# A change to a kernel

A Trainium2 kernel in raw Bass. Each change is traced through the code before it is run; then its result is given, and at the end why.

## The inputs

From the reference program:

~~~python
D_MODEL = 1024
BATCH = 1
SEQ = 512
DEPTH = 1
HEAD_DIM = 64
FOX_HEADS = 8
NSA_HEADS = 8
NSA_KV_HEADS = 2
CMP_BLOCK = 32
CMP_STRIDE = 16
CMP_HIDDEN = 256
SLC_BLOCK = 64
SLC_TOPK = 16
WINDOW = 512
Q_BLOCK = 128
N_GROUPS = 4
EXPERTS_PER_GROUP = 4
N_EXPERTS = N_GROUPS * EXPERTS_PER_GROUP
TOP_K_IN_GROUP = 2
D_EXPERT = 512
RMS_EPS = 1e-6
NEG_INF = -1e30
FORCE_SCORE = 1e4
FOX_W = FOX_HEADS * HEAD_DIM
NSA_W = NSA_HEADS * HEAD_DIM
NSA_KV_W = NSA_KV_HEADS * HEAD_DIM
IN_COLS = (FOX_W, FOX_W, FOX_W, FOX_HEADS,
           NSA_W, NSA_KV_W, NSA_KV_W, NSA_KV_W, NSA_KV_W, NSA_KV_W, NSA_KV_W, 3 * NSA_HEADS,
           D_MODEL, D_MODEL)
D_IN = sum(IN_COLS)
A_HEADS = 8
A_HEAD_DIM = 64
A_WIDTH = A_HEADS * A_HEAD_DIM
DECAY_LORA = 64
ICLR_LORA = 64
DECAY_SCALE = 0.6065306597
GN_EPS = 64e-5
B_HEADS = 8
QK_NOPE_DIM = 64
QK_ROPE_DIM = 32
V_HEAD_DIM = 64
Q_LORA_RANK = 256
KV_LORA_RANK = 128
B_WIDTH = B_HEADS * V_HEAD_DIM
ROPE_THETA = 10000.0
NORM_EPS = 1e-6
def setup_inputs(seed=0):
    out = dict(first_inputs(seed))
    for name, value in second_inputs(seed + 1).items():
        if name != "x":
            out[name + "_2"] = value
    return out
def setup_inputs(seed=0):
    import zlib
    import numpy as np
    out = dict(_drawn_inputs(seed))
    spreads = {}
    factors = {'fox_q_g': 6.794,
     'fox_k_g': 3.632,
     'nsa_q_g': 7.496,
     'nsa_k_g': 5.155,
     'b_router': 8.0,
     'b_gate_2': 23.002,
     'k_k_2': 47.704,
     'gn_bias_2': 57.281,
     'g_q_2': 8.0,
     'g_kv_2': 6.847,
     'w0_2': 3.307,
     'w_decay_up_2': 5.807,
     'w_iclr_up_2': 2.775,
     'k_a_2': 8.0,
     'gn_gain_2': 8.0}
    for name, (base, spread) in spreads.items():
        noise = np.random.default_rng([zlib.crc32(name.encode()), seed]).standard_normal(out[name].shape)
        drawn = base * np.exp(spread * noise) if base else spread * noise
        out[name] = __import__('jax').numpy.asarray(drawn.astype(out[name].dtype))
    for name, factor in factors.items():
        out[name] = (out[name] * factor).astype(out[name].dtype)
    return out
~~~

## The kernel

This version passes the check below. Parts that the changes do not touch are left out, as marked.

~~~python
from contextlib import ExitStack
import numpy as np
import concourse.bass as bass
from concourse import mybir
F32 = mybir.dt.float32
BF16 = mybir.dt.bfloat16
U32 = mybir.dt.uint32
I32 = mybir.dt.int32
ALU = mybir.AluOpType
ACT = mybir.ActivationFunctionType
AX = mybir.AxisListType
EPS = 1e-6
# ... lines 13 to 16 left out
def constants():
    p = np.arange(128)
    parts, off = [], {}
# ... lines 20 to 52 left out
class Eng:
    def __init__(self, eng, own):
        self.eng, self.own, self.n, self.seen = eng, own, 0, {}
    def wait_ge(self, sem, n):
        if self.seen.get(sem.name, 0) < n:
            self.eng.wait_ge(sem, n)
            self.seen[sem.name] = n
    def after(self):
# ... lines 61 to 69 left out
class Psum:
    def __init__(self, banks, rings, full, empty):
        self.banks, self.rings, self.sfull, self.sfree = banks, rings, full, empty
        self.at = {r: 0 for r in rings}
        self.uses = [0] * len(banks)
        self.table = {}
# ... lines 76 to 78 left out
        assert key not in self.table, key
# ... lines 80 to 84 left out
    def ap(self, key):
        return self.banks[self.table[key][0]]
    def full(self, key):
        return self.sfull[self.table[key][0]]
    def free(self, key):
        return self.sfree[self.table[key][0]]
    def filled(self, key):
        b, u = self.table[key]
        return self.sfull[b], u
    def drained(self, key):
        b, u = self.table[key]
        return self.sfree[b], u
class Weights:
    def __init__(self, slots, sems):
        self.slots, self.sems, self.count = slots, sems, [0] * len(slots)
        self.table, self.before, self.held, self.ends, self.n = {}, {}, {}, {}, 0
    def plan(self, name, k, cols, loads=1, ring=(0, 1, 2)):
        s = ring[self.n % len(ring)]
        self.n += 1
        self.count[s] += 16 * loads
        self.before[name], self.held[s] = self.held.get(s), name
        v = self.slots[s][:, 0:k * cols].rearrange("p (k n) -> p k n", n=cols)
        self.table[name] = (s, v, self.count[s])
    def ap(self, name):
        return self.table[name][1]
    def sem(self, name):
        return self.sems[self.table[name][0]]
    def loaded(self, name):
        return self.sem(name), self.table[name][2]
    def last(self, name, key):
        self.ends[name] = key
    def old(self, name):
        return self.ends[self.before[name]] if self.before[name] else None
class Hand:
    def __init__(self, sem):
        self.sem, self.n = sem, 0
# ... lines 121 to 123 left out
def weave(first, second, every=1):
# ... lines 125 to 138 left out
def pipe(items, *stages):
    for _ in steps(items, *stages):
        pass
def after_steps(n, g):
    for _ in range(n):
        yield 1
    yield from g
class Place:
    def __init__(self, t, n, at=0):
        self.t, self.n, self.at = t, n, at
# ... lines 149 to 162 left out
def flat(ap):
    return ap.rearrange("p a b -> p (a b)")
def wcols(w, c0, n, rows=1024):
    return w[0:rows, c0:c0 + n].rearrange("(k p) n -> p k n", p=128)
def build(nc, a, coff, out, xs_dram, ys_dram):
    with ExitStack() as ctx:
        sem = lambda name: ctx.enter_context(nc.semaphore(name))
        pt, vt, st, gt = nc.tensor, nc.vector, nc.scalar, nc.gpsimd
        pe = Eng(nc.tensor, sem("tensor_own"))
        ve = Eng(nc.vector, sem("vector_own"))
        ac = Eng(nc.scalar, sem("scalar_own"))
        po = Eng(nc.gpsimd, sem("gpsimd_own"))
        sy = Eng(nc.sync, sem("sync_own"))
        ncst = sum(v[1] for v in coff.values())
        sb = lambda name, shape, dt=F32: ctx.enter_context(nc.sbuf_tensor(name, shape, dt))
# ... lines 178 to 183 left out
        X = sb("X", [128, 4, 1024])
        HT = sb("HT", [128, 8, 512])
        NW = 3
        CAP, OV = 96, 10
# ... lines 188 to 193 left out
        SM = sb("SM", [128, 1024])
        ARN = 29050
        AR = sb("AR", [128, ARN])
        banks = [ctx.enter_context(nc.psum_tensor(f"pb{i}", [128, 512], F32))[:, :] for i in range(8)]
        P = Psum(banks, {"S": (0, 1, 2), "T": (3, 4, 5), "O": (6, 7)},
                 [sem(f"bank{i}_full") for i in range(8)], [sem(f"bank{i}_free") for i in range(8)])
        s_x = [sem(f"x{t}_loaded") for t in range(4)]
        s_const = sem("constants_loaded")
        s_rows = [sem(f"rows{i}_loaded") for i in range(2)]
# ... lines 203 to 219 left out
        s_bar = sem("stage_ends")
        s_x2 = sem("key_windows_copied")
        s_z = sem("zeros_written")
        s_win = sem("windows_ready")
        s_cmin = sem("compressed_scores_shifted")
# ... lines 225 to 230 stand in the diff
        s_slot = sem("slots_ready")
        s_oneh = sem("one_hots_ready")
        s_gath = [sem(f"tokens{i}_gathered") for i in range(3)]
# ... lines 234 to 268 left out
        s_mid = sem("middle_decays_ready")
        s_bg = [sem(f"gate_bias{i}_loaded") for i in range(2)]
# ... lines 271 to 280 left out
        s_out2 = sem("branch_rows_ready")
        s_added = sem("expert_rows_added")
        s_mix2 = sem("mixed_rows2_ready")
# ... lines 284 to 290 stand in the diff
        ALLT = range(4)
        mm = pt.matmul
        bar = {"n": 0}
        part = {}
        def barrier(e):
            e.eng.drain().then_inc(s_bar, 1)
            part[e.own.name] = part.get(e.own.name, 0) + 1
            e.wait_ge(s_bar, 4 * part[e.own.name])
# ... lines 299 to 307 left out
        def rstd_ac(m, y):
            ac.wait_ge(*mean_h.nxt())
            ac.chain(lambda: st.activation(y, m, ACT.Ln))
# ... lines 311 to 317 stand in the diff
        W.plan("nsa_c", 8, 256)
# ... lines 319 to 334 stand in the diff
                W.plan(("eu", step), 8, 512, 1, ering)
            if step > 0:
                W.plan(("ed", step - 1), 4, 1024, 1, ering)
        W.n = 0
        W.plan("latent", 8, 416)
        W.plan("uq", 2, 768)
        W.plan("ukv", 1, 1024)
        W.plan("z_b", 8, 512)
        W.plan("wa", 8, 128)
        W.plan("lora", 1, 512, 2)
        for name in ("rk", "rr", "rv", "z_a"):
            W.plan(name, 8, 512)
        for c in range(2):
            W.plan(("gate2", c, 1), 8, 512)
            W.plan(("up2", c, 1), 4, 512)
        for c in range(2):
            W.plan(("gate2", c, 0), 8, 512)
        W.plan("up2a", 4, 1024)
        W.plan(("w_o", 0), 8, 512)
        W.plan(("w_o", 1), 8, 512)
        def proj_pe(key, ring, lT, t, nk, w, c0, n):
            s = P.take(pe, ring, key)
            for k in range(nk):
                r = mm(s[:, 0:n], lT[:, k, t * 128:(t + 1) * 128], w[:, k, c0:c0 + n], start=k == 0, stop=k == nk - 1)
            r.then_inc(P.full(key), 1)
# ... lines 360 to 371 left out
        def start_sy():
            for t in ALLT:
                nc.sync.dma_start(X[:, t, :], a["x"][0, t * 128:(t + 1) * 128, :]).then_inc(s_x[t], 16)
# ... lines 375 to 377 left out
            nc.sync.dma_start(v[:, :, 0:8], wcols(w, 1536, 8)).then_inc(W.sem("gates"), 16)
            nc.sync.dma_start(v[:, :, 8:32], wcols(w, 2824, 24)).then_inc(W.sem("gates"), 16)
            sy.wait_ge(s_rowz, 1)
# ... lines 381 to 386 left out
        def start_po():
            po.wait_ge(s_rowz, 1)
# ... lines 389 to 398 left out
            gt.dma_start(ys_dram[OROW:2944, :].rearrange("(b p) d -> p b d", p=128),
                         AR[:, 22016:23040].unsqueeze(1).to_broadcast([128, 11, 1024])).then_inc(s_yz, 16)
            po.wait_ge(s_const, 16)
# ... lines 402 to 416 left out
            pe.wait_ge(*P.drained("columns"))
        def start_ac():
            both_tables()
# ... lines 420 to 429 stand in the diff
                c = slice(t, t + 1)
                st.activation(self.junk, X[:, t, :], ACT.Square, accum_out=self.ss[:, c]).then_inc(s_square, 1)
                rstd_ac(self.m[:, c], self.y[:, c])
            def scale_ve(self, t, stored=None):
# ... lines 434 to 436 left out
                if t > 1:
                    ve.wait_ge(*P.filled(("norm", self.tag, t - 2, 1)))
                    if stored is not None:
                        ve.wait_ge(stored, 16 * (t // 2))
                ve.after()
                vt.tensor_scalar(self.buf[:, t % 2, :], X[:, t, :], self.rs[:, c], None, ALU.mult).then_inc(s_xn, 1)
            def turn_pe(self, t):
# ... lines 444 to 449 left out
                    r.then_inc(P.full(("norm", self.tag, t, g)), 1)
            def turn_ve(self, t):
# ... lines 452 to 458 stand in the diff
            def turned(self, t, e):
                e.wait_ge(*P.drained(("norm", self.tag, t, 0)))
                e.wait_ge(*P.drained(("norm", self.tag, t, 1)))
        class HeadTurn:
            def __init__(self, scr, nh):
                self.sq = [scr.take(nh * 64) for _ in range(2)]
                self.u = [scr.take(512) for _ in range(2)]
                self.nh, self.twice = nh, 8 // nh
                self.sm = [small.take(nh) for _ in range(4)]
                self.na = self.nv = self.np = 0
# ... lines 469 to 472 left out
            def norm_ve(self, src, free, s, turned):
# ... lines 474 to 477 left out
                ve.chain(lambda: vt.reduce_sum(ss, q.rearrange("p (h d) -> p h d", d=64), AX.X))
                ve.after()
                rstd_ve(rs, ss, 64, m, y, s)
                if turned is not None:
                    ve.wait_ge(*P.filled(turned))
# ... lines 483 to 494 left out
            def turn_pe(self, tag):
                u = self.u[self.np % 2]
                self.np += 1
                turn4_pe(("turn", *tag), u, 4)
            def turn_ac(self, tag, dst, t, gcol):
                key = ("turn", *tag)
                ac.wait_ge(*P.filled(key))
                st.activation(dst[:, :, t * 128:(t + 1) * 128], P.ap(key).rearrange("p (h q) -> p h q", q=128),
                              ACT.Copy, scale=PT[:, gcol:gcol + 1]).then_inc(P.free(key), 1)
# ... lines 504 to 507 left out
        class AttendPairs:
            tags = ("fox", "slc", "win")
            def __init__(self, scr, place):
                self.sc = [scr.take(2, 512) for _ in range(3)]
                self.pT = [scr.take(2, 512) for _ in range(2)]
                self.R = scr.take(512)
                self.nm = {i: place.take(8) for i in order_i}
                self.rs = {i: place.take(8) for i in order_i}
                self.ri = [place.take(8) for _ in range(2)]
# ... lines 517 to 520 left out
            def steps_pe(self, tag, qT, kT, V):
                def score(x):
# ... lines 523 to 528 left out
                    for hp in range(2):
                        mm(s[hp][:, L - 128:L], identb[:, :], causb[:, :], start=False, stop=True,
                           skip_group_check=True).then_inc(P.full(("s", tag, n, hp)), 1)
                def turn(x):
# ... lines 533 to 562 left out
            def steps_ve(self, tag, bias, gate, fin):
# ... lines 564 to 572 left out
                def turn(x):
                    L, n = (x["i"] + 1) * 128, x["n"]
                    ve.wait_ge(*P.filled(("t", tag, n, 0)))
                    vt.tensor_copy(self.pT[n % 2][:, 0, 0:L], P.ap(("t", tag, n, 0))[:, 0:L]).then_inc(
                        P.free(("t", tag, n, 0)), 1)
# ... lines 578 to 594 left out
            def steps_ac(self, tag):
# ... lines 596 to 607 left out
                def turn(x):
                    L, n = (x["i"] + 1) * 128, x["n"]
                    ac.wait_ge(*P.filled(("t", tag, n, 1)))
                    st.copy(self.pT[n % 2][:, 1, 0:L], P.ap(("t", tag, n, 1))[:, 0:L]).then_inc(
                        P.free(("t", tag, n, 1)), 1)
# ... lines 613 to 625 left out
        class Attend:
            def __init__(self, scr, place):
                self.p = [scr.take(512) for _ in range(3)]
                self.pT = [scr.take(512) for _ in range(3)]
                self.nm = {i: place.take(8) for i in order_i}
                self.rs = {i: place.take(8) for i in order_i}
            def steps_pe(self, tag, qT, kT, V, kd):
                def score(x):
# ... lines 634 to 637 left out
                    mm(s[:, L - 128:L], nidentb[:, :], causb[:, :], start=False, stop=True,
                       skip_group_check=True).then_inc(P.full(("s", tag, n)), 1)
                def turn(x):
                    i, n = x["i"], x["n"]
                    pe.wait_ge(*P.drained(("s", tag, n)))
                    s = P.take(pe, "T", ("t", tag, n))
                    for j in range(i + 1):
                        r = pt.transpose(s[:, j * 128:(j + 1) * 128], self.p[n % 3][:, j * 128:(j + 1) * 128], ident)
                    r.then_inc(P.full(("t", tag, n)), 1)
# ... lines 647 to 656 left out
            def steps_ve(self, tag, before, fin):
# ... lines 658 to 665 left out
                def turn(x):
                    i, n = x["i"], x["n"]
                    L = (i + 1) * 128
                    ve.wait_ge(*P.filled(("t", tag, n)))
                    vt.tensor_copy(self.pT[n % 3][:, 0:L], P.ap(("t", tag, n))[:, 0:L]).then_inc(
                        P.free(("t", tag, n)), 1)
# ... lines 672 to 688 left out
        def divide_ve(dst, key, rs, ri, gate=None):
# ... lines 690 to 698 left out
        def turn4_pe(key, src, n, ring="T"):
            s = P.take(pe, ring, key)
            for j in range(n):
                r = pt.transpose(s[:, j * 128:(j + 1) * 128], src[:, j * 128:(j + 1) * 128], ident)
            r.then_inc(P.full(key), 1)
        def turn4_ac(key, dst, t, n):
            ac.wait_ge(*P.filled(key))
            st.activation(dst[:, 0:n, t * 128:(t + 1) * 128], P.ap(key)[:, 0:n * 128].rearrange(
                "p (k q) -> p k q", q=128), ACT.Copy).then_inc(P.free(key), 1)
        w1 = a["w_in"][0]
        ar = Place(AR, ARN)
        foT = ar.take(4, 512)
        noT = ar.take(4, 512)
        base1 = ar.at
# ... lines 713 to 716 left out
        scr = Place(AR, ARN, ar.at)
# ... lines 718 to 734 left out
        def norm1_ac():
            def scale(t):
                ac.wait_ge(s_x[t], 16)
                norm1.scale_ac(t)
            pipe(ALLT, scale, None, None, lambda t: fox_v_ac(t) if t < 2 else None)
        def norm1_ve():
            def scale(t):
                ve.wait_ge(s_x[t], 16)
                norm1.scale_ve(t)
# ... lines 744 to 786 left out
        def heads_pe(name, tag, n0):
# ... lines 788 to 790 left out
            def turn(t):
                pe.wait_ge(*P.drained((name, t)))
                ht8.turn_pe((tag, t))
# ... lines 794 to 800 left out
        def heads_ve(name, tag, before, s):
            for t in ALLT:
                turned = ("turn", tag, t - 2) if t > 1 else (("turn", before, t + 2) if before else None)
# ... lines 804 to 869 left out
        def nsa_pe():
# ... lines 871 to 874 left out
            def turn(t):
                pe.wait_ge(s_head, t + 1)
                ht4.turn_pe(("nkv", t))
# ... lines 878 to 1033 left out
        def cmp_ve():
# ... lines 1035 to 1066 left out
            for i in ALLT:
# ... lines 1068 to 1081 left out
                vt.tensor_tensor(pv, pv, bc(nm8, 32), ALU.subtract).then_inc(s_cmin, 1)
# ... lines 1083 to 1092 left out
                vt.tensor_copy(flat(pcT[i % 2]), P.ap(("ct", i))[:, 0:256]).then_inc(P.free(("ct", i)), 1)
# ... lines 1094 to 1102 left out
        def local_fin(j):
            def fin(i, key, R):
# ... lines 1105 to 1110 left out
                ve.after()
# ... lines 1112 to 1117 left out
        def local_pe():
            for t in ALLT:
                for tag in ("nq", "nkv"):
                    pe.wait_ge(*P.drained(("turn", tag, t)))
            for j, tag in enumerate(("slc", "win")):
                yield from att.steps_pe(tag, lambda p: nq[:, p, :], lambda p: kT2[:, 2 * j + p // 2, :],
                                        lambda p, hp, jt: vT2[:, jt, j * 128 + (p // 2) * 64:j * 128 + (p // 2) * 64 + 64])
        def local_ve():
            ve.wait_ge(s_nb, 32)
            for j, tag in enumerate(("slc", "win")):
                gate = lambda i: gates[:, i, :].rearrange("p (h c) -> p h c", c=3)[:, :, 1 + j]
                yield from att.steps_ve(tag, bias, gate, local_fin(j))
# ... lines 1130 to 1209 stand in the diff
            def logits(t):
# ... lines 1211 to 1231 stand in the diff
                if t > 1:
                    ve.wait_ge(*P.filled(("lg", t - 2)))
                vt.tensor_copy(lgp[t % 2], P.ap(("lgp", t))[:, 0:128]).then_inc(P.free(("lgp", t)), 1)
            def logits(t):
# ... lines 1236 to 1243 stand in the diff
        m1, m2, m3 = small.take(4), small.take(4), small.take(4)
        g1, gx = small.take(4, 4), small.take(4, 4)
        oh = small.take(4, 4)
# ... lines 1247 to 1252 left out
        p1, p2, ps_ = small.take(4), small.take(4), small.take(4)
# ... lines 1254 to 1262 left out
        op_ = Place(AR, ARN, 26456)
# ... lines 1264 to 1277 left out
        def route_ve():
# ... lines 1279 to 1286 left out
            vt.tensor_tensor(g1, gl, bc(m1, 4), ALU.subtract).then_inc(s_rt, 1)
# ... lines 1288 to 1296 left out
            vt.reduce_max(m3, e2, AX.X).then_inc(s_rt, 1)
# ... lines 1298 to 1403 left out
        ar = Place(AR, ARN, 4 * 4096)
# ... lines 1405 to 1411 left out
        def moe_pe():
            def turn(b):
# ... lines 1414 to 1475 left out
        def moe_ve():
            def turn(b):
# ... lines 1478 to 1542 left out
        def moe_po():
            def fetch(b):
# ... lines 1545 to 1550 left out
                at = bass.IndirectOffsetOnAxis(ap=slots[0:CAP, b:b + 1], axis=0)
# ... lines 1552 to 1665 left out
        ar = Place(AR, ARN)
# ... lines 1667 to 1675 left out
        scr = Place(AR, ARN, ar.at)
# ... lines 1677 to 1710 left out
            def scale(t):
                add_rows_ve(t)
                norm3.scale_ve(t)
# ... lines 1714 to 1716 left out
            def scale(t):
                ac.wait_ge(s_added, t + 1)
                norm3.scale_ac(t)
# ... lines 1720 to 1730 left out
        c1 = float(np.float32(6.28125))
# ... lines 1732 to 1882 left out
        ar = Place(AR, ARN, base2)
# ... lines 1884 to 2578 left out
        def last_ac():
# ... lines 2580 to 2583 left out
            for c in range(2):
                for t in ALLT:
                    ac.wait_ge(*P.filled(("wo2", c, t)))
                    st.copy(yo[:, t, c * 512:(c + 1) * 512], P.ap(("wo2", c, t))).then_inc(P.free(("wo2", c, t)), 1)
# ... lines 2588 to 2593 left out
        def last_ve():
            for t in ALLT:
# ... lines 2596 to 2602 left out
                vt.tensor_tensor(yo[:, t, :], yo[:, t, :], X[:, t, :], ALU.add).then_inc(s_yo, 1)
        def last_po():
            gt.dma_start(X[:, :, :], xv).then_inc(s_fin, 16)
            gt.dma_start(gpb, a["g_post_2"].unsqueeze(0).to_broadcast([128, 1024])).then_inc(s_fin, 16)
        def last_sy():
            for t in ALLT:
                sy.wait_ge(s_yo, t + 1)
                nc.sync.dma_start(outv[:, t, :], yo[:, t, :]).then_inc(s_out, 16)
            sy.wait_ge(s_out, 64)
# ... lines 2612 to 2639 left out
        def vector_first():
# ... lines 2641 to 2650 left out
            ffn_norm_ve()
            route_ve()
            moe_ve()
        def gpsimd_first():
            start_po()
# ... lines 2656 to 2662 stand in the diff
                po.wait_ge(s_yst[i], 32 * 3 * 8)
        def load(name, src):
            if W.old(name) is not None:
                sy.wait_ge(*P.filled(W.old(name)))
            nc.sync.dma_start(W.ap(name), src).then_inc(W.sem(name), 16)
        def experts_in(name, b):
            return a[name][0, b].rearrange("(k p) n -> p k n", p=128)
        def sync_first():
            start_sy()
            for name, c0 in (("fox_v", 1024), ("fox_q", 0), ("fox_k", 512), ("nsa_q", 1544), ("nsa_kv", 2312)):
                load(name, wcols(w1, c0, 512))
            load("nsa_c", wcols(w1, 2056, 256))
# ... lines 2675 to 2706 stand in the diff
            mla_pe()
            mla_att_pe()
            barrier(pe)
# ... lines 2710 to 2739 left out
        def gpsimd_second():
            add_rows_po()
            barrier(po)
            rwkv_zero_po()
            po.wait_ge(s_keep, 16)
            barrier(po)
            chunk_start_po()
            chunks_po()
            barrier(po)
            last_po()
        def sync_second():
# ... lines 2751 to 2755 left out
            sy.wait_ge(*P.filled(W.old("lora")))
# ... lines 2757 to 2803 left out
    for key, arr in arrays.items():
# ... lines 2805 to 2811 left out
~~~

## The check

Each version is built for the chip and then run in the instruction-level simulator with its race detector on. The run must end, and the outputs must be finite and agree with the reference within bounds. A version can fail by a data race, a semaphore race, a deadlock, NaN or inf, wrong values, a read of memory that it has not written, or a refusal by the build. The simulator fills memory that was never written with NaN and refuses most reads of bytes that still belong to an earlier tile. The race detector takes semaphore waits and drains, with what follows from them, as order. Queue order serves between TensorE's matmuls and transposes, except in the row-tile case below; on another engine it does not order a compute instruction's write after an earlier compute instruction's read, whatever the distance. It also counts as data races, when nothing orders them, two engines on one PSUM bank and 32-partition quadrant, reads included; two matmuls from different row tiles of one tiling mode into one bank and quadrant; and two Pool instructions in which different Q7 cores both read or both write the same 16 partitions, the cores being counted from each operand's start partition. A wait on an engine's compute instruction covers its earlier compute instructions. Most reads of SBUF or PSUM bytes last written under another tensor's name are refused, padding included.

## Change 1, to the kernel above

~~~diff
--- before.py
+++ after.py
@@ -225,6 +225,13 @@
         s_cexp = sem("compressed_exponentials")
         s_mx = sem("compressed_weights_ready")
         s_mix = sem("mixed_rows_ready")
+        s_left = sem("left_sums_ready")
+        s_right = sem("right_sums_ready")
+        s_part = sem("products_ready")
+        s_first = sem("first_products_copied")
+        s_mid = sem("product_sums_ready")
+        s_sg = sem("merge_gates_ready")
+        s_fadd = sem("first_products_added")
         s_rt = sem("routing_to_scalar")
         s_rta = sem("routing_from_scalar")
         s_pick = sem("picks_ready")
@@ -284,7 +291,7 @@
         s_fin = sem("final_rows_loaded")
         s_yo = sem("final_rows_ready")
         s_out = sem("rows_stored")
-        s_wt = [sem(f"weights{i}_loaded") for i in range(NW + 5)]
+        s_wt = [sem(f"weights{i}_loaded") for i in range(NW + 6)]
         small = Place(SM, 992)
         small_c = Place(SM, 1024, 992)
         smark = small.at
@@ -311,7 +318,7 @@
             ac.after()
             st.activation(y, y, ACT.Exp, scale=-0.5).then_inc(s_root, 1)
         W = Weights([Wt[:, i, :] for i in range(NW)] + [AR[:, 4096 * i:4096 * i + 4096] for i in range(4)]
-                    + [flat(HT)], s_wt)
+                    + [flat(HT), AR[:, 25344:25600]], s_wt)
         W.plan("gates", 8, 32, 2)
         for name in ("fox_v", "fox_q", "fox_k", "nsa_q", "nsa_kv"):
             W.plan(name, 8, 512)
@@ -319,16 +326,16 @@
         for nm_ in ("k", "v"):
             W.plan(f"cmp1_{nm_}", 16, 256)
             W.plan(f"cmp2_{nm_}", 2, 64)
+        for b in range(2):
+            for c in range(2):
+                W.plan(("gate", c, b), 8, 512)
+            W.plan(("up", b), 4, 1024)
         for c in range(2):
-            for b in range(2):
-                W.plan(("gate", c, b), 8, 512)
-                W.plan(("up", c, b), 4, 512)
-        W.plan(("w_out", 0), 8, 512)
-        W.plan("router", 8, 32, 3)
-        W.plan(("w_out", 1), 8, 512)
+            W.plan(("w_out", c), 8, 512)
+        W.plan("router", 8, 32, 3, (8,))
         in_slot = lambda name: W.table[name][0]
         W.n = 0
-        ering = (6, 3, 4, in_slot(("w_out", 0)), in_slot(("w_out", 1)), 5, in_slot("router"), 7)
+        ering = (5, 4, in_slot(("up", 1)), 6, in_slot(("w_out", 0)), in_slot(("w_out", 1)), 7, 3)
         for step in range(17):
             if step < 16:
                 W.plan(("eg", step), 8, 512, 1, ering)
@@ -420,10 +427,12 @@
             ac.wait_ge(s_const, 16)
             ac.wait_ge(*P.drained("columns"))
         class Norm:
-            def __init__(self, tag, n, gcol, at):
+            def __init__(self, tag, n, gcol, at, junk_at=None, to=HT):
                 scr = Place(AR, ARN, at)
-                self.tag, self.n, self.gcol = tag, n, gcol
+                self.tag, self.n, self.gcol, self.to = tag, n, gcol, to
                 self.buf = scr.take(2, 1024)
+                if junk_at is not None:
+                    scr = Place(AR, ARN, junk_at)
                 self.junk = scr.take(1024)
                 self.ss, self.rs, self.m, self.y = (scr.take(4) for _ in range(4))
             def scale_ac(self, t):
@@ -452,7 +461,7 @@
                 for g in range(2):
                     key = ("norm", self.tag, t, g)
                     ve.wait_ge(*P.filled(key))
-                    vt.tensor_tensor(HT[:, 4 * g:4 * g + 4, t * 128:(t + 1) * 128],
+                    vt.tensor_tensor(self.to[:, 4 * g:4 * g + 4, t * 128:(t + 1) * 128],
                                      P.ap(key).rearrange("p (k q) -> p k q", q=128),
                                      bc(PT[:, self.gcol + 4 * g:self.gcol + 4 * g + 4], 128),
                                      ALU.mult).then_inc(P.free(key), 1)
@@ -1130,80 +1139,220 @@
         def local_ac():
             yield from att.steps_ac("slc")
             yield from att.steps_ac("win")
-        ar = Place(AR, ARN, base1)
-        mix = ar.take(4, 1024)
-        mixT = ar.take(8, 512)
-        ar.at = 4 * 4096
-        sg = [ar.take(512) for _ in range(3)]
-        tb = [ar.take(512) for _ in range(2)]
-        mitems = [(c, b, t) for c in range(2) for b in range(2) for t in ALLT]
-        mix_n = {x: n for n, x in enumerate(mitems)}
+        class Seven:
+            def __init__(self, tag, n, n_left, names, sums, firsts, after):
+                self.tag, self.n, self.nl, self.names, self.after = tag, n, n_left, names, after
+                self.S1, self.S2, self.S4 = sums[0:3]
+                self.T1, self.T2, self.T4 = sums[3:6]
+                self.p1 = firsts
+                self.b11, self.b21 = W.ap(names[0])[:, 0:4, :], W.ap(names[0])[:, 4:8, :]
+                self.b12, self.b22 = W.ap(names[1])[:, 0:4, :], W.ap(names[1])[:, 4:8, :]
+            def key(self, bank, i):
+                return (self.tag, bank, i)
+            def part(self, j, i):
+                return s_part, 8 * self.n + 2 * j + i + 1
+            def first(self, i):
+                return s_first, 2 * self.n + i + 1
+            def read(self, j, i):
+                return s_mid, 6 * self.n + 2 * j + i + 1
+            def left(self, j):
+                return s_left, 4 * self.nl + j
+            def right(self, j):
+                return s_right, 4 * self.n + j
+            def left_po(self, A):
+                a11, a21, a12, a22 = A[:, 0:4, 0:256], A[:, 0:4, 256:512], A[:, 4:8, 0:256], A[:, 4:8, 256:512]
+                gt.tensor_tensor(self.S1, a21, a22, ALU.add).then_inc(s_left, 1)
+                po.wait_ge(*self.left(1))
+                gt.tensor_tensor(self.S2, self.S1, a11, ALU.subtract).then_inc(s_left, 1)
+                po.wait_ge(*self.left(2))
+                gt.tensor_tensor(self.S4, a12, self.S2, ALU.subtract).then_inc(s_left, 1)
+                gt.tensor_tensor(a21, a11, a21, ALU.subtract).then_inc(s_left, 1)
+            def right_po(self):
+                for name in self.names:
+                    po.wait_ge(*W.loaded(name))
+                if self.after is not None:
+                    po.wait_ge(*P.filled(self.after.key("y", 1)))
+                gt.tensor_tensor(self.T1, self.b12, self.b11, ALU.subtract).then_inc(s_right, 1)
+                po.wait_ge(*self.right(1))
+                gt.tensor_tensor(self.T2, self.b22, self.T1, ALU.subtract).then_inc(s_right, 1)
+                gt.tensor_tensor(self.b12, self.b22, self.b12, ALU.subtract).then_inc(s_right, 1)
+                po.wait_ge(*self.right(2))
+                gt.tensor_tensor(self.T4, self.b21, self.T2, ALU.subtract).then_inc(s_right, 1)
+            def steps_pe(self, A, ready=None):
+                half = lambda x, i: x[:, :, 128 * i:128 * i + 128]
+                a11, a21, a12, a22 = A[:, 0:4, 0:256], A[:, 0:4, 256:512], A[:, 4:8, 0:256], A[:, 4:8, 256:512]
+                def product(bank, l, r, go_on=False):
+                    for k in range(4):
+                        m = mm(bank, l[:, k, :], r[:, k, :], start=k == 0 and not go_on, stop=k == 3,
+                               skip_group_check=go_on)
+                    return m
+                for name in self.names:
+                    pe.wait_ge(*W.loaded(name))
+                banks = {}
+                for i in range(2):
+                    if ready is not None:
+                        ready(0, i)
+                    x = banks["x", i] = P.take(pe, "ST"[i], self.key("x", i))
+                    product(x, half(a11, i), self.b11).then_inc(s_part, 1)
+                    yield 1
+                for i in range(2):
+                    if ready is not None:
+                        ready(1, i)
+                    pe.wait_ge(*self.first(i))
+                    product(banks["x", i], half(a12, i), self.b21, True).then_inc(P.full(self.key("x", i)), 1)
+                    yield 1
+                pe.wait_ge(*self.right(1))
+                pe.wait_ge(*self.left(1))
+                for i in range(2):
+                    z = banks["z", i] = P.take(pe, "ST"[i], self.key("z", i))
+                    product(z, half(self.S1, i), self.T1).then_inc(s_part, 1)
+                    yield 1
+                pe.wait_ge(*self.right(2))
+                pe.wait_ge(*self.left(2))
+                for i in range(2):
+                    y = banks["y", i] = P.take(pe, "SO"[i], self.key("y", i))
+                    product(y, half(self.S2, i), self.T2).then_inc(s_part, 1)
+                    yield 1
+                pe.wait_ge(*self.left(3))
+                for i in range(2):
+                    pe.wait_ge(*self.read(0, i))
+                    product(banks["z", i], half(self.S4, i), self.b22, True).then_inc(P.full(self.key("z", i)), 1)
+                    yield 1
+                pe.wait_ge(*self.right(3))
+                pe.wait_ge(*self.left(4))
+                for i in range(2):
+                    pe.wait_ge(*self.read(1, i))
+                    product(banks["y", i], half(a21, i), self.b12, True).then_inc(s_part, 1)
+                    yield 1
+                pe.wait_ge(*self.right(4))
+                for i in range(2):
+                    pe.wait_ge(*self.read(2, i))
+                    product(banks["y", i], half(a22, i), self.T4, True).then_inc(P.full(self.key("y", i)), 1)
+                    yield 1
+                W.last(self.names[0], self.key("y", 1))
+                W.last(self.names[1], self.key("y", 1))
+            def first_ac(self, i, before):
+                ac.wait_ge(*self.part(0, i))
+                if before is not None:
+                    ac.wait_ge(*P.drained(before.key("y", i)))
+                st.copy(self.p1[i], P.ap(self.key("x", i))).then_inc(s_first, 1)
+        mix = Place(AR, ARN, base1).take(4, 1024)
+        sg1 = Place(AR, ARN, 8192).take(4, 1024)
+        mixT = HT
+        ar = Place(AR, ARN, 3 * 4096)
+        right_sums = [ar.take(4, 512) for _ in range(3)]
+        firsts = [ar.take(512) for _ in range(2)]
+        p5s = [ar.take(512) for _ in range(2)]
+        p6s = [ar.take(512) for _ in range(2)]
+        left_sums = [Place(AR, ARN, x).take(4, 256) for x in (22016, 23040, 24320)]
+        sums = left_sums + right_sums
+        gate7 = []
+        for b in range(2):
+            gate7.append(Seven(("mg", b), b, 0, [("gate", c, b) for c in range(2)], sums, firsts,
+                               gate7[0] if b else None))
+        out7 = Seven("wo", 2, 1, [("w_out", c) for c in range(2)], sums, firsts, gate7[1])
+        uitems = [(t, c) for t in ALLT for c in range(2)]
+        def gate_ready(b, t, c):
+            if t < 2 and c == 0:
+                return P.drained(gate7[b].key("x", t))
+            return s_sg, 6 * b + {(0, 1): 1, (1, 1): 2, (2, 1): 3, (3, 1): 4, (2, 0): 5, (3, 0): 6}[(t, c)]
+        def merge_left_po():
+            po.wait_ge(*P.filled(("cmp1", 1)))
+            gate7[0].left_po(HT)
+        def merge_po():
+            for b in range(2):
+                gate7[b].right_po()
+        def up_go_pe(b, x):
+            t, c = x
+            pe.wait_ge(*W.loaded(("up", b)))
+            proj_pe(("mu", b, x), "S", (foT, noT)[b], t, 4, W.ap(("up", b)), 512 * c, 512)
+            W.last(("up", b), ("mu", b, x))
+        def mix_turn_pe(x):
+            t, c = x
+            pe.wait_ge(s_mix, uitems.index(x) + 1)
+            turn4_pe(("mt", x), mix[:, t, c * 512:(c + 1) * 512], 4)
         def merge_pe():
-            def go(x):
-                c, b, t = x
-                pe.wait_ge(*W.loaded(("gate", c, b)))
-                proj_pe(("mg", x), "S", HT, t, 8, W.ap(("gate", c, b)), 0, 512)
-                pe.wait_ge(*W.loaded(("up", c, b)))
-                proj_pe(("mu", x), "O", (foT, noT)[b], t, 4, W.ap(("up", c, b)), 0, 512)
-                W.last(("gate", c, b), ("mg", x))
-                W.last(("up", c, b), ("mu", x))
-            def turn(x):
-                c, b, t = x
-                if b == 1:
-                    pe.wait_ge(s_mix, 4 * c + t + 1)
-                    turn4_pe(("mt", c, t), mix[:, t, c * 512:(c + 1) * 512], 4)
-            pipe(mitems, go, turn)
+            for _ in gate7[0].steps_pe(HT):
+                pass
+            for x in uitems:
+                up_go_pe(0, x)
+            for _ in gate7[1].steps_pe(HT):
+                pass
+            for n, x in enumerate(uitems):
+                up_go_pe(1, x)
+                if n > 0:
+                    mix_turn_pe(uitems[n - 1])
         def merge_ac():
-            def go(x):
-                n = mix_n[x]
-                ac.wait_ge(*P.filled(("mg", x)))
-                if n > 2:
-                    ac.wait_ge(*P.drained(("mu", mitems[n - 3])))
-                st.activation(sg[n % 3], P.ap(("mg", x)), ACT.Sigmoid).then_inc(P.free(("mg", x)), 1)
-            def turn(x):
-                c, b, t = x
-                if b == 1:
-                    turn4_ac(("mt", c, t), mixT[:, 4 * c:4 * c + 4, :], t, 4)
-            pipe(mitems, go, turn)
+            for b, to in enumerate((mix, sg1)):
+                g = gate7[b]
+                for i in range(2):
+                    g.first_ac(i, gate7[0] if b else None)
+                for i in range(2):
+                    ac.wait_ge(*P.filled(g.key("x", i)))
+                    st.activation(to[:, i, 0:512], P.ap(g.key("x", i)), ACT.Sigmoid).then_inc(P.free(g.key("x", i)), 1)
+                for t, c, ready in ((0, 1, P.drained(g.key("z", 0))), (1, 1, P.drained(g.key("z", 1))),
+                                    (2, 1, g.read(2, 0)), (3, 1, g.read(2, 1)),
+                                    (2, 0, P.drained(g.key("y", 0))), (3, 0, P.drained(g.key("y", 1)))):
+                    s = to[:, t, c * 512:(c + 1) * 512]
+                    ac.wait_ge(*ready)
+                    st.activation(s, s, ACT.Sigmoid).then_inc(s_sg, 1)
+            for t, c in uitems:
+                turn4_ac(("mt", (t, c)), mixT[:, 4 * c:4 * c + 4, :], t, 4)
         def merge_ve():
-            for x in mitems:
-                c, b, t = x
-                n = mix_n[x]
-                m = mix[:, t, c * 512:(c + 1) * 512]
-                ve.wait_ge(*P.filled(("mu", x)))
-                ve.wait_ge(*P.drained(("mg", x)))
-                if b == 0:
-                    vt.tensor_tensor(m, P.ap(("mu", x)), sg[n % 3], ALU.mult).then_inc(P.free(("mu", x)), 1)
-                else:
-                    y = tb[n % 2]
-                    vt.tensor_tensor(y, P.ap(("mu", x)), sg[n % 3], ALU.mult).then_inc(P.free(("mu", x)), 1)
-                    ve.wait_ge(*P.drained(("mu", x)))
-                    ve.wait_ge(*P.drained(("mu", (c, 0, t))))
-                    vt.tensor_tensor(m, m, y, ALU.add).then_inc(s_mix, 1)
-        norm2 = Norm("n2", 1, 8, 23000)
+            for b, to in enumerate((mix, sg1)):
+                g = gate7[b]
+                x, y, z = ([P.ap(g.key(n, i)) for i in range(2)] for n in "xyz")
+                if b:
+                    ve.wait_ge(*gate7[0].read(2, 1))
+                for i in range(2):
+                    ve.wait_ge(*g.first(i))
+                    ve.wait_ge(*g.part(1, i))
+                    vt.tensor_tensor(p5s[i], z[i], firsts[i], ALU.add).then_inc(s_mid, 1)
+                if b:
+                    ve.wait_ge(*P.drained(gate7[0].key("z", 1)))
+                for i in range(2):
+                    ve.wait_ge(*g.part(2, i))
+                    vt.tensor_tensor(p6s[i], y[i], firsts[i], ALU.add).then_inc(s_mid, 1)
+                for i in range(2):
+                    ve.wait_ge(*P.filled(g.key("z", i)))
+                    ve.wait_ge(*g.read(1, i))
+                    vt.tensor_tensor(to[:, i, 512:1024], z[i], p6s[i], ALU.add).then_inc(P.free(g.key("z", i)), 1)
+                for i in range(2):
+                    ve.wait_ge(*g.part(3, i))
+                    vt.tensor_tensor(to[:, 2 + i, 512:1024], y[i], p5s[i], ALU.add).then_inc(s_mid, 1)
+                for i in range(2):
+                    ve.wait_ge(*P.filled(g.key("y", i)))
+                    vt.tensor_tensor(to[:, 2 + i, 0:512], y[i], firsts[i], ALU.add).then_inc(P.free(g.key("y", i)), 1)
+                for t, c in uitems:
+                    key = ("mu", b, (t, c))
+                    s, m = (v[:, t, c * 512:(c + 1) * 512] for v in (to, mix))
+                    ve.wait_ge(*P.filled(key))
+                    ve.wait_ge(*gate_ready(b, t, c))
+                    vt.tensor_tensor(s, P.ap(key), s, ALU.mult).then_inc(P.free(key), 1)
+                    if b:
+                        ve.wait_ge(*P.drained(key))
+                        ve.wait_ge(*P.drained(("mu", 0, (t, c))))
+                        vt.tensor_tensor(m, m, s, ALU.add).then_inc(s_mix, 1)
+        HT2 = AR[:, 0:4096].rearrange("p (k n) -> p k n", n=512)
+        norm2 = Norm("n2", 1, 8, 19456, 26456, HT2)
         small.at = smark
         lg = small.take(4, 20)
-        lgp = [Place(AR, ARN, 26200).take(256)[:, 128 * i:128 * i + 128] for i in range(2)]
-        def w_out_pe(c, t):
-            pe.wait_ge(*W.loaded(("w_out", c)))
-            for cc in range(2):
-                pe.wait_ge(*P.drained(("mt", cc, 3)))
-            proj_pe(("wo", c, t), "S", mixT, t, 8, W.ap(("w_out", c)), 0, 512)
-            W.last(("w_out", c), ("wo", c, t))
-        def w_out_ve(c, t):
-            xs = X[:, t, c * 512:(c + 1) * 512]
-            ve.wait_ge(*P.filled(("wo", c, t)))
-            vt.tensor_tensor(xs, P.ap(("wo", c, t)), xs, ALU.add).then_inc(P.free(("wo", c, t)), 1)
+        lgp = [Place(AR, ARN, 25600).take(256)[:, 128 * i:128 * i + 128] for i in range(2)]
         def ffn_norm_pe():
-            for t in ALLT:
-                w_out_pe(0, t)
+            def ready(c, i):
+                pe.wait_ge(*P.drained(("mt", (i, c))))
+            w = out7.steps_pe(mixT, ready)
+            next(w)
+            mix_turn_pe(uitems[-1])
+            for _ in range(11):
+                next(w)
             def parts(t):
                 norm2.turned(t, pe)
                 pe.wait_ge(*W.loaded("router"))
                 s = P.take(pe, "S", ("lgp", t))
                 for k in range(8):
                     o = 32 * (k % 4)
-                    r = mm(s[o:o + 32, 0:128], W.ap("router")[:, k, :], HT[:, k, t * 128:(t + 1) * 128],
+                    r = mm(s[o:o + 32, 0:128], W.ap("router")[:, k, :], HT2[:, k, t * 128:(t + 1) * 128],
                            start=k < 4, stop=k > 3)
                 r.then_inc(P.full(("lgp", t)), 1)
                 W.last("router", ("lgp", t))
@@ -1211,21 +1360,57 @@
                 pe.wait_ge(*P.drained(("lgp", t)))
                 s = P.take(pe, "S", ("lg", t))
                 mm(s[:, 0:20], lgp[t % 2], C["eye32"], start=True, stop=True).then_inc(P.full(("lg", t)), 1)
-            pipe(ALLT, lambda t: w_out_pe(1, t), norm2.turn_pe, None, parts, logits)
+            norm2.turn_pe(0)
+            next(w)
+            norm2.turn_pe(1)
+            next(w)
+            next(w, None)
+            parts(0)
+            norm2.turn_pe(2)
+            parts(1)
+            logits(0)
+            norm2.turn_pe(3)
+            parts(2)
+            logits(1)
+            parts(3)
+            logits(2)
+            logits(3)
+        def row_ready(e, t):
+            e.wait_ge(*P.drained(out7.key("x", t) if t < 2 else out7.key("y", t - 2)))
+            e.wait_ge(*(P.drained(out7.key("z", t)) if t < 2 else out7.read(2, t - 2)))
         def ffn_norm_ac():
+            for i in range(2):
+                out7.first_ac(i, gate7[1])
             both_tables()
+            for t in ALLT:
+                row_ready(ac, t)
+                norm2.scale_ac(t)
+        def ffn_norm_ve():
+            x, y, z = ([P.ap(out7.key(n, i)) for i in range(2)] for n in "xyz")
+            low, high = ([X[:, t, 512 * c:512 * c + 512] for t in ALLT] for c in range(2))
+            for i in range(2):
+                ve.wait_ge(*P.filled(out7.key("x", i)))
+                vt.tensor_tensor(low[i], x[i], low[i], ALU.add).then_inc(P.free(out7.key("x", i)), 1)
+            for i in range(2):
+                ve.wait_ge(*out7.part(1, i))
+                ve.wait_ge(s_fadd, 6)
+                vt.tensor_tensor(high[2 + i], z[i], high[2 + i], ALU.add).then_inc(s_mid, 1)
+            for i in range(2):
+                ve.wait_ge(*out7.part(2, i))
+                vt.tensor_tensor(high[i], y[i], high[i], ALU.add).then_inc(s_mid, 1)
+            for i in range(2):
+                ve.wait_ge(*P.filled(out7.key("z", i)))
+                ve.wait_ge(*out7.read(1, i))
+                vt.tensor_tensor(high[i], z[i], high[i], ALU.add).then_inc(P.free(out7.key("z", i)), 1)
+            def with_third(i):
+                ve.wait_ge(*out7.part(3, i))
+                ve.wait_ge(*out7.read(0, i))
+                vt.tensor_tensor(high[2 + i], y[i], high[2 + i], ALU.add).then_inc(s_mid, 1)
+            def with_last(i):
+                ve.wait_ge(*P.filled(out7.key("y", i)))
+                vt.tensor_tensor(low[2 + i], y[i], low[2 + i], ALU.add).then_inc(P.free(out7.key("y", i)), 1)
             def scale(t):
-                for c in range(2):
-                    ac.wait_ge(*P.drained(("wo", c, t)))
-                norm2.scale_ac(t)
-            pipe(ALLT, scale, None, None, None)
-        def ffn_norm_ve():
-            for t in ALLT:
-                w_out_ve(0, t)
-            def scale(t):
-                w_out_ve(1, t)
-                for c in range(2):
-                    ve.wait_ge(*P.drained(("wo", c, t)))
+                row_ready(ve, t)
                 norm2.scale_ve(t, s_spill[t % 2])
             def parts(t):
                 ve.wait_ge(*P.filled(("lgp", t)))
@@ -1236,8 +1421,35 @@
                 ve.wait_ge(*P.filled(("lg", t)))
                 vt.tensor_tensor(lg[:, t, :], P.ap(("lg", t))[:, 0:20], BR[:, 8:28],
                                  ALU.add).then_inc(P.free(("lg", t)), 1)
-            pipe(ALLT, scale, norm2.turn_ve, None, parts, logits)
+            scale(0)
+            with_third(0)
+            scale(1)
+            with_third(1)
+            norm2.turn_ve(0)
+            with_last(0)
+            scale(2)
+            norm2.turn_ve(1)
+            with_last(1)
+            parts(0)
+            scale(3)
+            norm2.turn_ve(2)
+            parts(1)
+            logits(0)
+            norm2.turn_ve(3)
+            parts(2)
+            logits(1)
+            parts(3)
+            logits(2)
+            logits(3)
         def ffn_norm_po():
+            out7.right_po()
+            for x in uitems:
+                po.wait_ge(*P.drained(("mt", x)))
+            out7.left_po(mixT)
+            for i in range(2):
+                po.wait_ge(*out7.first(i))
+                for s in (X[:, i, 512:1024], X[:, 2 + i, 512:1024], X[:, 2 + i, 0:512]):
+                    gt.tensor_tensor(s, s, firsts[i], ALU.add).then_inc(s_fadd, 1)
             for t in ALLT:
                 po.wait_ge(s_xn, 4 + t + 1)
                 gt.dma_start(xs_dram[t * 128:(t + 1) * 128, :], norm2.buf[:, t % 2, :]).then_inc(s_spill[t % 2], 16)
@@ -2656,7 +2868,9 @@
             fox_bias_po()
             barrier(po)
             nsa_po()
+            merge_left_po()
             barrier(po)
+            merge_po()
             ffn_norm_po()
             moe_po()
             for i in range(2):
@@ -2675,32 +2889,30 @@
             for nm_ in ("k", "v"):
                 load(f"cmp1_{nm_}", a[f"cmp_{nm_}_w1"][0].rearrange("(j p) n -> p j n", p=128))
                 load(f"cmp2_{nm_}", a[f"cmp_{nm_}_w2"][0].rearrange("(j p) n -> p j n", p=128))
+            for b, up in enumerate(("w_fox_up", "w_nsa_up")):
+                for c in range(2):
+                    load(("gate", c, b), wcols(w1, 2848 + 1024 * b + 512 * c, 512))
+                load(("up", b), a[up][0].rearrange("(k p) n -> p k n", p=128))
+                if b == 0:
+                    sy.wait_ge(s_bar, 8)
+                    v = W.ap("router")
+                    for c0, c1, name in ((0, 4, "w_group"), (4, 20, "w_router"), (20, 32, "w_router")):
+                        nc.sync.dma_start(v[:, :, c0:c1], a[name][0].rearrange("(k p) n -> p k n", p=128)[
+                            :, :, 0:c1 - c0]).then_inc(W.sem("router"), 16)
             for c in range(2):
-                for b, up in enumerate(("w_fox_up", "w_nsa_up")):
-                    load(("gate", c, b), wcols(w1, 2848 + 1024 * b + 512 * c, 512))
-                    load(("up", c, b), wcols(a[up][0], 512 * c, 512, 512))
-            load(("w_out", 0), wcols(a["w_out"][0], 0, 512))
+                load(("w_out", c), wcols(a["w_out"][0], 512 * c, 512))
             ahead = [(n, name, b) for step in range(17)
                      for n, name, b in (("eg", "w_gate", step), ("eu", "w_up", step), ("ed", "w_down", step - 1))
                      if 0 <= b < 16]
-            empty = {6: [], 3: [("mu", mitems[-1])], 4: [("mt", 1, 3)], 5: [("wo", 1, 3)],
-                     7: [("lgp", 3)]}
+            turned = ("mt", uitems[-1])
+            empty = {5: turned, 4: turned, 6: out7.key("z", 1), 7: out7.key("y", 1), 3: ("lgp", 3)}
             def load_expert(n, name, b):
                 if W.old((n, b)) is None:
-                    for key in empty[in_slot((n, b))]:
-                        sy.wait_ge(*P.filled(key))
+                    sy.wait_ge(*P.filled(empty[in_slot((n, b))]))
                 load((n, b), experts_in(name, b))
-            sy.wait_ge(s_bar, 8)
-            load_expert(*ahead[0])
-            sy.wait_ge(*P.filled(W.old("router")))
-            v = W.ap("router")
-            for c0, c1, name in ((0, 4, "w_group"), (4, 20, "w_router"), (20, 32, "w_router")):
-                nc.sync.dma_start(v[:, :, c0:c1], a[name][0].rearrange("(k p) n -> p k n", p=128)[:, :, 0:c1 - c0]).then_inc(
-                    W.sem("router"), 16)
-            load(("w_out", 1), wcols(a["w_out"][0], 512, 512))
-            for i, x in enumerate(ahead[1:]):
+            for i, x in enumerate(ahead):
                 load_expert(*x)
-                if i == 24:
+                if i == 25:
                     over_count_sync()
         def tensor_second():
             latent_norm_pe()
~~~

### Trace

1. The hunks in order.
 - Seven new semaphores: s_left, s_right, s_part, s_first, s_mid, s_sg, s_fadd. `s_wt` goes to NW+6 = 9.
 - Weight slot 8 is AR 25344:25600. The plan has whole `up` weights, both `w_out` in the ring, router in slot 8, and a new `ering`.
 - `Norm` gains `junk_at` and `to`; `turn_ve` writes `self.to`.
 - The merge and w_out become class `Seven` (a seven-product scheme) with sums in AR; mixT is HT and norm2 writes HT2 = AR 0:4096.
 - The ffn norm is hand-ordered on PE and VE; Pool adds `firsts` into X.
 - Pool calls `merge_left_po` before its second barrier and `merge_po` after it. The sync loads are reordered.

2. Algebra. Is each output quadrant right? S1=a21+a22, S2=S1-a11, S4=a12-S2, a21'=a11-a21; T1=b12-b11, T2=b22-T1, b12'=b22-b12, T4=b21-T2. x = P1+P2 = C11. z = S1T1+S4b22, and `z + p6s` adds S2T2+P1: C12. y = S2T2+a21'b12', and `y + p5s` adds S1T1+P1: C22. Then y gains a22·T4 and takes `firsts`: C21, with the sign absorbed in T4. Right. Outputs go to rows i or 2+i and columns 0:512 or 512:1024, matching token halves and weight c.

3. Slots. The ring runs gates 0, fox_v 1, fox_q 2, fox_k 0, nsa_q 1, nsa_kv 2, nsa_c 0, cmp1_k 1, cmp2_k 2, cmp1_v 0, cmp2_v 1, gate(0,0) 2, gate(1,0) 0, up0 1, gate(0,1) 2, gate(1,1) 0, up1 1, w_out0 2, w_out1 0. So `ering` is (5,4,1,6,2,0,7,3), eight distinct slots. Slots number 3+4+1+1 = 9, as `s_wt`. Router is 8×32 = 256 columns, filling slot 8.

4. AR map in words: foT/noT 0:4096, mix to 8192, sg1 to 12288, T1 to 14336, T2 to 16384, T4 to 18432, firsts to 19456, p5s to 20480, p6s to 21504, S1 22016:23040, S2 to 24064, S4 24320:25344, router to 25600, lgp to 25856, junk and statistics 26456:27496. norm2.buf is 19456:21504, over p5s and p6s. The merge tiles live together do not overlap.

5. Counts. s_part per instance: x 1,2; z 3,4; y 5,6; a21' 7,8, as `8*n+2*j+i+1`. s_mid: p5s 1,2; p6s 3,4; C22 5,6. In out7 the s_mid order is z, y, `with_third`, also 1 to 6. s_sg: six per b, in the order of the `gate_ready` table. s_left: 1..4 serves both gates, 5..8 out7. s_right: 4 per instance. Each is raised by one engine.

6. PSUM reads in the middle of a group. x: AC reads after `part(0,i)`, PE adds after `first(i)`. z: VE after `part(1,i)`, PE after `read(0,i)`. y: PE waits `read(1,i)`, then `read(2,i)`. The Trainium skill's PSUM page allows a synchronised read of a partial sum, and bits stay set until the next first matmul there; the go-on products use `start=False`. No engine meets PE on a bank.

7. Pool chains. a21 is overwritten after S1 read it: `po.wait_ge(*self.left(1))` precedes. b12 is overwritten after T1 read it: `right(1)`. T2 to T4 has `right(2)`. Every operand is SBUF, legal on Pool.

8. Reuse between instances. T1 of gate7[1] waits `filled(after.key("y",1))`, which PE issues after `right(4)`; the old T reads are done. `firsts[i]` is rewritten after `drained(before y i)`; p5s after `gate7[0].read(2,1)`; p6s after drained z1. gate(0,1) reloads slot 2 after y1 filled, past Pool's b21 read by `right(4)`. HT becomes mixT only after `filled(mt)`, behind gate7[1] on PE.

9. Expert loads. Slots 5 and 4 wait for the last `mt`: PE's last mix read, and sg1 was read before s_mix. Slot 6 waits z1 of out7, but Pool reads T2 for T4 and PE has not yet waited `right(4)`. Can the DMA overwrite T2? PE waited `left(3)`, raised by Pool after all of `right_po`; a wait on an engine's compute instruction covers its earlier compute instructions. Closed. Slot 7 waits y1, the last HT read; slot 3 waits ("lgp",3), the last HT2 read.

10. Generator. Seven pairs give 14 yields. One `next`, eleven, then two, then `next(w, None)` runs `W.last`. The twelfth is a21' for i=1; the last pair waits `read(2,i)`, raised by `with_third(i)`.

11. Deadlock in merge. The mu items on PE need S banks, the first freed by AC's sigmoid of x0 and the others by VE; VE needs AC's sigmoids, which need only products already issued and VE's own sums before them. In out7, x0 is issued before the last mix turn; `first_ac` follows all eight `turn4_ac`, and PE waits `first` only afterwards. Pool's left_po needs all mt drained, which AC does without Pool. VE's `s_fadd` 6 needs `first` and Pool past its left_po. No cycle.

12. Ffn order. PE: turn0, y0, turn1, y1, parts0, turn2, parts1, logits0, turn3. VE: scale0, third0, scale1, third1, turn0, last0, scale2, turn1, last1, parts0, scale3, turn2, parts1, logits0, turn3. If turn1 takes a T bank of turn0, VE reaches turn_ve(0) after scale1 and third1, both ready. scale2 needs y0 drained (last0) and the spill of row 0 at 16; Pool issues it after s_xn 5. turn2 follows turn_ve(1). It advances to the end.

13. VE touches the halves of rows that Pool adds to only after `ve.wait_ge(s_fadd, 6)`. AC's `row_ready` covers both halves: x and z for t<2, y and read(2) for others.

14. norm2.buf over p5s/p6s: VE's first write follows waits on out7, whose left sums need the mix and so gate7[1]'s reads. HT2 over foT/noT: turn_ve(0) follows all mu matmuls.

15. Early Pool work. `merge_left_po` writes HT's a21 quarter and AR 22016:25344 while local attention may run. It waits `filled(("cmp1",1))`; PE has passed the projections printed before that. The attention tiles' places, the wait on the s_yz source at 22016, and later HT readers are left out. S4 skipping 24064:24320 does not prove a clash. The router load waits `s_bar` 8, two barriers. Junk overlaps `op_` at 26456; VE waits on the norm before routing and Pool passes s_xn 8 before `moe_po`.

16. Weighing. No printed line fails. The riskiest access is the early write of the left sums and of HT before the barrier, with `po.wait_ge(*P.filled(("cmp1", 1)))` closing the HT side and its scratch side unseen; next is the slot 6 load, closed by `left(3)`. The forecast is that the version passes.

Verdict before the run: it passes the check (chance of passing: 76 in 100).

### Result

The version failed with a data race.

~~~text
RaceCondition: Single-core race (core 0)
READ(SM) without proper synchronization with prior op WRITE(SM) which is Activation instruction #508, but this READ is only synchronized with Activation instructions through #507.
Prior Instruction I-10497 : ACT Activation out=[dt.float32@SM_set+80:[[1024, 128], [1, 64]]] in=[dt.float32@SM_set+80:[[1024, 128], [1, 64]], 0, -0.6065306597, 0] func=ActivationFunctionType.Exp  update:S[middle_decays_ready]++1
Current Instruction I-11422 : DVE TensorTensor wait:S[vector_own]>=293 out=[dt.float32@SM_set+209:[[1024, 128], [16, 4], [1, 15]]] in=[dt.float32@SM_set+81:[[1024, 128], [16, 4], [1, 15]], dt.float32@SM_set+144:[[1024, 128], [16, 4], [1, 15]]] op=AluOpType.mult 
~~~

## Trying a fix

The read is the Vector `TensorTensor` I-11422 on SM 81 and 144; the prior write is the Activation `Exp` I-10497, which raises `middle_decays_ready`. The change adds `s_mid = sem("product_sums_ready")`, but the kernel already has `s_mid = sem("middle_decays_ready")` further down in `build`. The methods and functions look `s_mid` up when called, after both lines, so all get the second semaphore. Three instances of `Seven` then raise it 3 * 6 = 18 times before the second branch uses it. Its waits there, in left-out lines, likely count from zero, so 18 early increments let Vector pass before `Exp`. Step 5 took the counts of `s_mid` alone. A repair has to give the product sums their own variable. Renaming the new uses is right because they are all printed; the old ones are not.

~~~diff
--- before.py
+++ after.py
@@ -230,5 +230,5 @@
         s_part = sem("products_ready")
         s_first = sem("first_products_copied")
-        s_mid = sem("product_sums_ready")
+        s_prodsum = sem("product_sums_ready")
         s_sg = sem("merge_gates_ready")
         s_fadd = sem("first_products_added")
@@ -1155,5 +1155,5 @@
                 return s_first, 2 * self.n + i + 1
             def read(self, j, i):
-                return s_mid, 6 * self.n + 2 * j + i + 1
+                return s_prodsum, 6 * self.n + 2 * j + i + 1
             def left(self, j):
                 return s_left, 4 * self.nl + j
@@ -1308,10 +1308,10 @@
                     ve.wait_ge(*g.first(i))
                     ve.wait_ge(*g.part(1, i))
-                    vt.tensor_tensor(p5s[i], z[i], firsts[i], ALU.add).then_inc(s_mid, 1)
+                    vt.tensor_tensor(p5s[i], z[i], firsts[i], ALU.add).then_inc(s_prodsum, 1)
                 if b:
                     ve.wait_ge(*P.drained(gate7[0].key("z", 1)))
                 for i in range(2):
                     ve.wait_ge(*g.part(2, i))
-                    vt.tensor_tensor(p6s[i], y[i], firsts[i], ALU.add).then_inc(s_mid, 1)
+                    vt.tensor_tensor(p6s[i], y[i], firsts[i], ALU.add).then_inc(s_prodsum, 1)
                 for i in range(2):
                     ve.wait_ge(*P.filled(g.key("z", i)))
@@ -1320,5 +1320,5 @@
                 for i in range(2):
                     ve.wait_ge(*g.part(3, i))
-                    vt.tensor_tensor(to[:, 2 + i, 512:1024], y[i], p5s[i], ALU.add).then_inc(s_mid, 1)
+                    vt.tensor_tensor(to[:, 2 + i, 512:1024], y[i], p5s[i], ALU.add).then_inc(s_prodsum, 1)
                 for i in range(2):
                     ve.wait_ge(*P.filled(g.key("y", i)))
@@ -1395,8 +1395,8 @@
                 ve.wait_ge(*out7.part(1, i))
                 ve.wait_ge(s_fadd, 6)
-                vt.tensor_tensor(high[2 + i], z[i], high[2 + i], ALU.add).then_inc(s_mid, 1)
+                vt.tensor_tensor(high[2 + i], z[i], high[2 + i], ALU.add).then_inc(s_prodsum, 1)
             for i in range(2):
                 ve.wait_ge(*out7.part(2, i))
-                vt.tensor_tensor(high[i], y[i], high[i], ALU.add).then_inc(s_mid, 1)
+                vt.tensor_tensor(high[i], y[i], high[i], ALU.add).then_inc(s_prodsum, 1)
             for i in range(2):
                 ve.wait_ge(*P.filled(out7.key("z", i)))
@@ -1406,5 +1406,5 @@
                 ve.wait_ge(*out7.part(3, i))
                 ve.wait_ge(*out7.read(0, i))
-                vt.tensor_tensor(high[2 + i], y[i], high[2 + i], ALU.add).then_inc(s_mid, 1)
+                vt.tensor_tensor(high[2 + i], y[i], high[2 + i], ALU.add).then_inc(s_prodsum, 1)
             def with_last(i):
                 ve.wait_ge(*P.filled(out7.key("y", i)))
~~~

All six increments and the one place that builds the waits move together to `product_sums_ready`, which was already allocated, so the semaphore total stays the same. The product counts still run from 1 to 18, and `middle_decays_ready` starts the second branch at zero, as before the change. The remaining risks are another new name that a left-out line binds again, and a later fault or wrong values that the race hid. A pass is likely. Chance of passing: 88 in 100.

The patched version passed the check.

The run confirms that the race went once the product sums had their own variable; the patched version was not run on a chip. This cures the fault: Vector's waits in the second branch no longer meet the product counts. It gives up no part of the change. That the second branch counts from zero was a guess at left-out lines. The eight changed lines, in six hunks, form one rename, tested together.

## Why change 1 failed

The deciding rule is Python's name binding: a nested function reads a variable of `build` when it is called, so the last binding serves. `Eng.wait_ge` adds to it: `row_ready(ve, 3)` asks for `out7.read(2, 1)`, 12 + 4 + 1 + 1, so `self.seen` holds 18 and later Vector waits on that semaphore up to 18 emit nothing. Before the change one binding served one handshake. A chip would be exposed too: the Trainium skill's architecture page says that engines run in parallel and synchronise only through semaphores.

The trace in hindsight. Step 5 counted `s_mid` correctly within the product code, but assumed that the name still meant the semaphore created in the first hunk. Its closing sentence, "Each is raised by one engine", is false for `s_mid`: Vector raises it in the product code, and the message shows an Activation instruction raising the same semaphore, `middle_decays_ready`. Step 1 had listed it among "Seven new semaphores" without comparing it with existing names, although the kernel prints the older binding below the place of the insertion.

That line and `self.seen` in `Eng.wait_ge` show before any run that the product counts leak into another handshake. Step 16's "No printed line fails" therefore passed over it, and ranked the early Pool writes and the slot 6 load as the risks. The patched version leaves those lines as they were and passes.

To carry over. When a change adds semaphores under short Python names in a long builder function, search the whole function for each name: a later binding silently merges two counts, and a cache of waits already seen can then drop the older handshake's waits.
